# A change to a kernel

A Trainium2 kernel in raw Bass. Each change is traced through the code before it is run; then its result is given, and at the end why.

## The inputs

From the reference program:

~~~python
D_MODEL = 1024
BATCH = 1
SEQ = 1024
DEPTH = 2
CTX_LEN = 256
GRID_W = 64
N_MIXERS = 2
NA_HEADS = 16
NA_HEAD_DIM = D_MODEL // NA_HEADS
NA_WIN_ROWS = 8
NA_WIN_COLS = 16
DIFF_HEADS = 8
DIFF_HEAD_DIM = D_MODEL // (2 * DIFF_HEADS)
ROPE_THETA = 10000.0
Q_BLOCK = 128
N_EXPERTS = 16
N_GROUPS = 4
EXPERTS_PER_GROUP = N_EXPERTS // N_GROUPS
TOP_K = 2
D_EXPERT = 1024
N_MOD = 6
NORM_EPS = 1e-6
N_NA_LAYERS = (DEPTH + 1) // 2
N_DIFF_LAYERS = DEPTH // 2
kernel_name = "hybrid_natten_diffattn_grouped_moe_dit"
_drawn_inputs = setup_inputs
def setup_inputs(seed: int = 0) -> dict:
    key = jax.random.key(seed)
    ks = jax.random.split(key, 19)
    d = D_MODEL
    inv = d ** -0.5
    def normal(k, shape, std):
        return jax.random.normal(k, shape, jnp.float32) * std
    return {
        "x": normal(ks[0], (BATCH, SEQ, d), 1.0),
        "c": normal(ks[1], (BATCH, d), 1.0),
        "ctx": normal(ks[2], (BATCH, CTX_LEN, d), 1.0),
        "c_ctx": normal(ks[3], (d,), 1.0),
        "mod_w": normal(ks[4], (DEPTH, d, N_MOD * d), 0.5 * inv),
        "mod_b": normal(ks[5], (DEPTH, N_MOD * d), 0.02),
        "norm_mix": 1.0 + normal(ks[6], (DEPTH, d), 0.02),
        "norm_ffn": 1.0 + normal(ks[7], (DEPTH, d), 0.02),
        "w_qkv": normal(ks[8], (DEPTH, d, 3 * d), inv),
        "w_o": normal(ks[9], (DEPTH, d, d), inv),
        "na_rpb": normal(ks[10], (N_NA_LAYERS, NA_HEADS, 2 * NA_WIN_ROWS - 1, 2 * NA_WIN_COLS - 1), 0.1),
        "diff_lambda": normal(ks[11], (N_DIFF_LAYERS, 4, DIFF_HEAD_DIM), 0.1),
        "diff_subln": 1.0 + normal(ks[12], (N_DIFF_LAYERS, 2 * DIFF_HEAD_DIM), 0.02),
        "router_w": normal(ks[13], (d, N_EXPERTS), inv),
        "router_b": normal(ks[14], (N_EXPERTS,), 0.01),
        "expert_w_gate": normal(ks[15], (DEPTH, N_EXPERTS, d, D_EXPERT), inv),
        "expert_w_up": normal(ks[16], (DEPTH, N_EXPERTS, d, D_EXPERT), inv),
        "expert_w_down": normal(ks[17], (DEPTH, N_EXPERTS, D_EXPERT, d), D_EXPERT ** -0.5),
        "final_norm": 1.0 + normal(ks[18], (d,), 0.02),
    }
def setup_inputs(seed=0):
    import zlib
    import numpy as np
    out = dict(_drawn_inputs(seed))
    spreads = {}
    factors = {'norm_mix': 3.398, 'na_rpb': 4.908, 'diff_subln': 8.0, 'final_norm': 2.908}
    for name, (base, spread) in spreads.items():
        noise = np.random.default_rng([zlib.crc32(name.encode()), seed]).standard_normal(out[name].shape)
        drawn = base * np.exp(spread * noise) if base else spread * noise
        out[name] = jnp.asarray(drawn.astype(out[name].dtype))
    for name, factor in factors.items():
        out[name] = (out[name] * factor).astype(out[name].dtype)
    return out
~~~

## The kernel

This version passes the check below. Parts that the changes do not touch are left out, as marked.

~~~python
import math
from contextlib import ExitStack
import concourse.bass as bass
import numpy as np
from concourse import mybir
F32 = mybir.dt.float32
I32 = mybir.dt.int32
ACT = mybir.ActivationFunctionType
ALU = mybir.AluOpType
AX = mybir.AxisListType
P = 128
D = 1024
KD = D // P
# ... lines 14 to 18 left out
HALF = 512
# ... lines 20 to 34 left out
NARROW = 64
FIXED = NE - 1
FIRST = (FIXED, FIXED - 1)
REST = (P, NARROW)
RANKS = (tuple(range(FIXED)), (0, 1, 13, 2, 14, *range(3, 13)))
ITEMS = tuple(tuple(r[n] for n in o) for r, o in zip(ROOMS, RANKS))
# ... lines 41 to 45 left out
ROOM_MAX = max(max(r) for r in ROOMS)
ROOM0 = max(r[0] for r in ITEMS)
LAM_INIT = 0.8 - 0.6 * math.exp(-0.3 * (2 - 1))
C_ID, C_TRI, C_ONE, C_PERM = 0, 128, 256, 384
# ... lines 50 to 75 left out
    both = rows[:, None, :, None] & cols.reshape(P, 3, 1, BLOCK_W)
# ... lines 77 to 111 left out
def build(nc, a):
# ... lines 113 to 134 left out
    with top:
# ... lines 136 to 143 left out
        ps = top.enter_context(nc.psum_tensor("ps", [P, 8 * HALF], F32))
        bank = lambda n, c0=0, c1=HALF: ps[:, n * HALF + c0:n * HALF + c1]
        ident = con[:, C_ID:C_ID + P]
# ... lines 147 to 166 left out
        def modulation():
            with ExitStack() as c:
# ... lines 169 to 197 left out
                def _(pe):
# ... lines 199 to 208 left out
                    shift_scale = ident.rearrange("p (q r) -> p q r", r=QUART)[:, :, 0:2]
# ... lines 210 to 239 left out
        def normed(l, mode, T, source, hT=None, rw=None, attn=None, wq=None, w_in=None):
            with ExitStack() as c:
# ... lines 242 to 315 left out
                def _(pe):
# ... lines 317 to 340 left out
                    def transposes(t):
# ... lines 342 to 344 left out
                        for k in range(KD):
                            b = tbank(t) + k // 4
                            m = nc.tensor.transpose(bank(b, (k % 4) * P, (k % 4 + 1) * P), hr[:, t % 3, k * P:(k + 1) * P], ident)
# ... lines 348 to 373 left out
                def _(act):
                    for u in step_range:
# ... lines 376 to 386 left out
                        if mode != "final" and at(u, L_EV):
# ... lines 388 to 391 left out
                            for b in range(on_act(t)):
# ... lines 393 to 398 left out
                                else:
                                    m = nc.scalar.activation(hT[:, 4 * b:4 * b + 4, col(t)], bank(tbank(t) + b).rearrange("p (k n) -> p k n", n=P), ACT.Copy)
# ... lines 401 to 405 left out
                def _(dve):
                    if source == "project":
                        dve.wait_ge(wo_in, 16 * (4 + streams))
                    for u in step_range:
# ... lines 410 to 423 left out
                        if by_column and at(u, L_SC):
# ... lines 425 to 428 left out
                            nc.vector.tensor_scalar(diag[:, t % 2, :], ident, rstd[:, t:t + 1], None, ALU.mult).then_inc(s_sc, 1)
# ... lines 430 to 497 left out
        def neighbourhood(hT, oT, wo_in, wq, w_in):
            with ExitStack() as c:
# ... lines 500 to 533 left out
                NS = len(order)
# ... lines 535 to 556 left out
                r0 = np.cumsum([0] + [rounds(i) for i in range(NS)]).tolist()
                NR = r0[-1]
# ... lines 559 to 625 left out
                def _(pool):
                    pool.sem_inc(s_tab, 1)
# ... lines 628 to 632 left out
                    def tables(g, first):
# ... lines 634 to 642 left out
                        for h in range(2):
                            nc.gpsimd.tensor_tensor(v(tb[:, h, T_EDGE:T_EDGE + NEAR]), back(h),
                                                    con[:, C_EDGE:C_INT].unsqueeze(1).to_broadcast([P, 3, P]), ALU.add).then_inc(s_tab, 1)
# ... lines 646 to 649 left out
                    for n in range(0, rest.shape[1], 16):
                        m = min(16, rest.shape[1] - n)
                        pool.dma_start(rest[:, n:n + m, :], zeros.unsqueeze(1).to_broadcast([P, m, HALF])).then_inc(s_cleared, 16)
# ... lines 653 to 656 left out
                def _(pe):
# ... lines 658 to 697 left out
                    def transposes(g, i, first=False):
                        n = len(near_keys(order[i]))
                        for h in range(2):
                            pe.wait_ge(s_nm, g * 2 * NS + 2 * i + h + 1)
                            for k in range(min(n, 4)):
                                m = nc.tensor.transpose(PT(h)[:, k * P:(k + 1) * P], pb[:, i % 2, h, k * P:(k + 1) * P], ident)
                            m.then_inc(s_T, 1)
                        if n > 4:
                            if not first or i:
                                pe.wait_ge(s_oT, g * NS + i)
                            for h in range(2):
                                m = nc.tensor.transpose(FIFTH[:, h, :], pb[:, i % 2, h, 4 * P:5 * P], ident)
                            m.then_inc(s_T, 1)
                    def values(g, par, i, first):
                        if i == 0:
                            pe.wait_ge(s_v, g * 3 + 3)
                        pe.wait_ge(s_pT, g * NR + r0[i + 1])
# ... lines 715 to 722 left out
                    def modulate(g, i):
                        p = g * NS + i
                        pe.wait_ge(s_pT, g * NR + r0[i + 1] + 1)
# ... lines 726 to 748 left out
                    pe.sem_inc(s_mm, len(EARLY))
# ... lines 750 to 831 left out
                def _(act):
                    def take(par, z, b):
                        kind, c0, w = z
                        if kind == "q":
                            nc.scalar.activation(qT[:, par, c0:c0 + w], bank(b, 0, w), ACT.Copy, scale=SCALE).then_inc(s_qk, 1)
                        else:
                            nc.scalar.activation(kT[:, par, c0:c0 + w], bank(b, 0, w), ACT.Copy).then_inc(s_qk, 1)
# ... lines 839 to 844 left out
                    def take_probs(g, i):
                        n = min(len(near_keys(order[i])), 4)
                        for h in range(2):
                            act.wait_ge(s_T, g * NR + r0[i] + h + 1)
                            nc.scalar.activation(pT[:, h, 0:n * P], PT(h)[:, 0:n * P], ACT.Copy).then_inc(s_pT, 1)
                        if rounds(i) > 2:
                            act.wait_ge(s_T, g * NR + r0[i] + 3)
                            nc.scalar.activation(pT[:, :, 4 * P:5 * P], FIFTH, ACT.Copy).then_inc(s_pT, 1)
# ... lines 853 to 876 left out
        def differential(hT, oT, wo_in, wq, w_in):
            with ExitStack() as c:
# ... lines 879 to 887 left out
                maps = lambda g, t: spare if isinstance(g, int) and g == GROUPS - 1 and t % 2 else pr
# ... lines 889 to 956 left out
                def _(pe):
# ... lines 958 to 1000 left out
                    def transposes(g, t, r):
# ... lines 1002 to 1004 left out
                        for i in range(i0, i1):
                            mm = nc.tensor.transpose(bank(TB(r), (i - i0) * P, (i - i0 + 1) * P), maps(g, t)[0][:, i * P:(i + 1) * P], ident)
# ... lines 1007 to 1014 left out
                    def out_transpose(g, t):
                        pe.wait_ge(s_osb, g * LT + t + 1)
                        nc.tensor.transpose(OT, osb[:, t % 2, :], ident).then_inc(s_oTp, 1)
# ... lines 1018 to 1076 left out
                    pe.sem_inc(s_mm, len(EARLY))
# ... lines 1078 to 1102 left out
                def _(act):
                    act.wait_ge(s_lam, 2)
                    nc.scalar.activation(lams[:, 2:4], lams[:, 0:2], ACT.Exp).then_inc(s_lam, 1)
                    def take(g, par, n, b):
# ... lines 1107 to 1114 left out
                        nc.scalar.activation(dst, bank(b, 0, w), ACT.Copy, scale=SCALE if kind == "q" else 1.0).then_inc(s_qk, 1)
# ... lines 1116 to 1119 left out
                    def take_probs(g, t, r):
                        i0, i1 = rounds[r]
                        act.wait_ge(s_T, (g * LT + t) * NR + r + 1)
                        nc.scalar.activation(pT[:, i0 * P:i1 * P], bank(TB(r), 0, (i1 - i0) * P), ACT.Copy).then_inc(s_pT, 1)
                    def outT(g, t):
                        act.wait_ge(s_oTp, g * LT + t + 1)
                        act.wait_ge(s_lam, 6)
                        nc.scalar.activation(oT[:, bass.ds(g * NTOK + t * P, P)], OT, ACT.Copy, scale=gsub[:, 0:1]).then_inc(s_oT, 1)
# ... lines 1128 to 1164 left out
                def _(dve):
# ... lines 1166 to 1192 left out
                    def maxima(g, t):
                        at = (g * LT + t) * NC
                        for n, (c0, w) in enumerate(pieces):
                            for m in range(2):
                                dve.wait_ge(s_S, at + 2 * n + m + 1)
                                nc.vector.tensor_tensor_reduce(out=maps(g, t)[m][:, c0:c0 + w], in0=S(m, n), in1=zero[:, 0:1].to_broadcast([P, w]),
# ... lines 1199 to 1274 left out
        def experts(l, ring, p_in, token, gate, xg, s_xg):
            FB = D // P
            CM = ROOM_MAX
            F = FIRST[l]
            LASTB = BLOCKS0[l][F]
            NB = -(-CM // P)
            room = lambda j: ITEMS[l][j] if isinstance(j, int) and j < F else REST[l]
            slot = lambda j: SLOT0[l][j] if isinstance(j, int) and j < F else j * P + (SLOT0[l][FIXED] - F * P)
            narrow = lambda j: room(j) == NARROW
            first_block = lambda j: BLOCKS0[l][j] if isinstance(j, int) and j < F else j + (BLOCKS0[l][FIXED] - F)
            blocks = lambda j: [(n * P, min(room(j), (n + 1) * P)) for n in range(-(-room(j) // P))]
            per_round = lambda j: 2 if room(j) <= 256 else 1
            by_rows = lambda j: room(j) <= P
            def before(amounts, rest):
                total = [sum(amounts[:n]) for n in range(F + 1)]
                return lambda j: total[j] if isinstance(j, int) and j <= F else j * rest + (total[F] - F * rest)
            moved = before([16 * len(blocks(j)) for j in range(F)], 16)
            stored = before([16 * (2 if narrow(j) else len(blocks(j))) for j in range(F)], 32 if REST[l] == NARROW else 16)
            narrows = before([int(narrow(j)) for j in range(F)], int(REST[l] == NARROW))
            OLD = F if REST[l] == NARROW else 0
            OLD_ST = 32 * OLD
            halves = before([2 * len(blocks(j)) for j in range(F)], 2)
            turned = before([KD // per_round(j) for j in range(F)], KD // 2)
            turned_back = lambda j: sum(0 if by_rows(n) else KD for n in range(j))
            yrows = lambda j: sum(0 if by_rows(n) else 2 for n in range(j))
            LAST_STEPS = 8
            with ExitStack() as c:
# ... lines 1302 to 1308 left out
                s_ix, s_own, s_part, s_xt, s_xT, s_gu, s_sg, s_a, s_y, s_yT, s_yt, s_yr, s_st, s_go = (sem(c, n) for n in (
# ... lines 1310 to 1313 left out
                s_hid, s_ht, s_pg = sem(c, "hidden_rows"), sem(c, "hidden_transposed"), sem(c, "rows_waited")
                hidb = lambda n: bank((3, 5)[n], 0, 2 * P)
                if l == 1:
                    at_z = rows[:, 2, HALF:HALF + 4]
                    at_zi = slots[:, LT:NT, :].rearrange("p t i -> p (t i)")
                    flat = lambda q, r: ring[:, q, :, :].rearrange("p k f -> p (k f)")[:, r * D:(r + 1) * D]
                    pair = ((x[:, LT, :], x[:, LT + 1, :]), (yr[:, 1, :], yr[:, 2, :]), (xg[:, 1, :], xg[:, 2, :]),
# ... lines 1321 to 1325 left out
                    same = aT[:, 0, P:2 * P]
                    final_row = rows[:, 1, :]
                    s_pair = [sem(c, f"y_in{n}") for n in range(LT)]
                    (s_zero, s_zs, s_nr, s_xz, s_zx, s_zxT, s_zc, s_id, s_sum, s_x, s_ss, s_rs, s_h, s_xs, s_out, s_back, s_my, s_zz,
# ... lines 1330 to 1336 left out
                B0, C0 = len(blocks(0)), room(0)
# ... lines 1338 to 1344 left out
                hi, lo, g4a, g4b, gw = (r(n, T * NG * 2) for n in ("hi", "lo", "g4a", "g4b", "gw"))
                t1, gt = r("t1", T), r("gt", T * 2)
                rb = router_bias
                tot, nch, cend, cbuf, base = (r(n, NE) for n in ("total", "chunks", "end", "endb", "base"))
                cmpb = r("compare", NE * 16)
                key, rank, room_of, slot0, jump, order = (r(n, NE) for n in ("key", "rank", "room", "slot0", "jump", "order"))
                tab = r("table", 64)
                cmpt = r("compare_items", 64 * NE)
                slotf, pastf, first = r("slotf", T * 2), r("pastf", T * 2), r("first_place", T)
                tok = r("tok", NT + P + ROOM0)
                blkf, row = (r(n, 2 * T).rearrange("p (i t) -> p i t", i=2) for n in ("blockf", "row"))
                row_marks = r("at_row", 2 * T * P)
                at_row = row_marks.rearrange("p (n c) -> p n c", c=P)
                at_first = row_marks[:, 0:T * C0].rearrange("p (t c) -> p t c", c=C0)
                spread = 2 * T * 2 * NB_ALL
                at_blk = (yr[:, :, :].rearrange("p b d -> p (b d)")[:, 0:spread] if l == 0 else r("at_block", spread)).rearrange(
                    "p (n w b) -> p n w b", w=2, b=NB_ALL)
                blk = table[:, 0:2 * T].rearrange("p (i t) -> p i t", i=2)
                past = table[:, 2 * T:4 * T]
                s_sig, s_ch, s_cnt, s_pos, s_tok, s_inv, s_idx, s_inv0, s_idx0, s_twice = (sem(c, n) for n in (
                    "rt_sigmoid", "rt_chain", "rt_counted", "rt_ranked", "rt_tok_in", "rt_slots_inverted", "rt_tokens_taken",
                    "rt_first_inverted", "rt_first_taken", "rt_gates_twice"))
                TWICE = bank(7, 0, NB_ALL)
                GX, TOK, GC = bank(5, 0, NB_ALL), bank(5, NB_ALL, 2 * NB_ALL), bank(4, 0, NB_ALL)
                bc = lambda ap, shape: ap.to_broadcast(shape)
                CH_OH, CH_BLK, CH_GATE, CH_FIRST, CH_END, CH_TABLE = [0], [0, 0], [0], [0, 0], [0], [0]
# ... lines 1371 to 1377 stand in the diff
                def _(dve):
                    if OLD:
                        dve.sem_inc(s_hid, 2 * OLD)
                    ch = Steps(dve, s_ch)
                    v = nc.vector
                    TE = lambda z: z[:, 0:W].rearrange("p (t e) -> p t e", e=NE)
                    TGE = lambda z: z[:, 0:W].rearrange("p (t g e) -> p t g e", g=NG, e=EPG)
                    TG = lambda z: z[:, 0:T * NG].rearrange("p (t g) -> p t g", g=NG)
                    TG2 = lambda z: z[:, 0:T * NG * 2].rearrange("p (t g b) -> p t g b", g=NG, b=2)
                    dve.wait_ge(s_sig, 1)
                    ch.then(v.tensor_tensor(TE(sel), TE(sc), bc(rb[:, :].unsqueeze(1), [P, T, NE]), ALU.add))
                    flat_pairs = sel[:, :].rearrange("p (n i) -> p n i", i=2)
                    v.tensor_tensor(lo[:, 0:W // 2], flat_pairs[:, :, 0], flat_pairs[:, :, 1], ALU.min)
                    ch.then(v.tensor_tensor(hi[:, 0:W // 2], flat_pairs[:, :, 0], flat_pairs[:, :, 1], ALU.max))
                    h2 = hi[:, 0:W // 2].rearrange("p (n i) -> p n i", i=2)
                    l2 = lo[:, 0:W // 2].rearrange("p (n i) -> p n i", i=2)
                    N4 = T * NG
                    v.tensor_tensor(g4a[:, 0:N4], h2[:, :, 0], h2[:, :, 1], ALU.max)
                    v.tensor_tensor(g4b[:, 0:N4], h2[:, :, 0], h2[:, :, 1], ALU.min)
                    ch.then(v.tensor_tensor(gw[:, 0:N4], l2[:, :, 0], l2[:, :, 1], ALU.max))
                    ch.then(v.tensor_tensor(g4b[:, 0:N4], g4b[:, 0:N4], gw[:, 0:N4], ALU.max))
                    ch.then(v.tensor_tensor(g4a[:, 0:N4], g4a[:, 0:N4], g4b[:, 0:N4], ALU.add))
                    def first_of_max(dst, src, n, prio):
                        vv = lambda z: z[:, 0:T * n].rearrange("p (t e) -> p t e", e=n)
                        ch.then(v.tensor_reduce(t1[:, :], vv(src), AX.X, ALU.max))
                        ch.then(v.tensor_tensor(vv(dst), vv(src), bc(t1[:, :].unsqueeze(2), [P, T, n]), ALU.is_equal))
                        ch.then(v.tensor_tensor(vv(dst), vv(dst), bc(prio.unsqueeze(1), [P, T, n]), ALU.mult))
                        ch.then(v.tensor_reduce(t1[:, :], vv(dst), AX.X, ALU.max))
                        ch.then(v.tensor_tensor(vv(dst), vv(dst), bc(t1[:, :].unsqueeze(2), [P, T, n]), ALU.is_equal))
# ... lines 1407 to 1427 left out
                    for n, (a0, a1) in enumerate(((0, T // 2), (T // 2, T))):
                        ch.then(v.tensor_tensor(at_first[:, a0:a1, :], bc(first[:, a0:a1].unsqueeze(2), [P, a1 - a0, C0]),
                                                bc(tok[:, NT + P:NT + P + C0].unsqueeze(1), [P, a1 - a0, C0]), ALU.is_equal))
# ... lines 1431 to 1438 left out
                    for n, (r0, r1) in enumerate(blocks(0)):
                        dve.wait_ge(s_inv0, n + 1)
                        v.tensor_copy(token[0:r1 - r0, n:n + 1], bank(5 - n, 0, 1)[0:r1 - r0, :]).then_inc(s_idx0, 1)
# ... lines 1442 to 1450 left out
                    ch.then(v.tensor_tensor(c3, inner(rank[:, :]), outer(con[:, C_RANK + l * NE:C_RANK + (l + 1) * NE]), ALU.is_equal))
                    ch.then(v.tensor_tensor(c3, c3, inner(iota), ALU.mult))
                    ch.then(v.tensor_reduce(order[:, :], c3, AX.X, ALU.add))
                    for dst, c0 in ((room_of, C_ROOM), (slot0, C_SLOT0)):
                        ch.then(v.tensor_tensor(c3, outer(rank[:, :]), inner(iota), ALU.is_equal))
# ... lines 1456 to 1461 left out
                    ch.then(v.scalar_tensor_tensor(out=nch[:, :], in0=rank[:, :], scalar=float(FIXED), in1=nch[:, :], op0=ALU.is_equal, op1=ALU.max))
# ... lines 1463 to 1497 left out
                    def marked(i):
                        ch.then(v.tensor_tensor(at_row[:, i * T:(i + 1) * T, :], bc(n2(row[:, i:i + 1, :]), [P, T, P]),
                                                bc(tok[:, NT:NT + P].unsqueeze(1), [P, T, P]), ALU.is_equal))
                        n = slice(i * T, (i + 1) * T)
                        gated, named = marks[:, 0, n, :], marks[:, 1, n, :]
                        ch.then(v.tensor_tensor(gated, bc(n2(blkf[:, i:i + 1, :]), [P, T, NB_ALL]), bc(blks.unsqueeze(1), [P, T, NB_ALL]), ALU.is_equal))
# ... lines 1504 to 1506 left out
                    def item_tables():
                        ch.then(v.tensor_scalar(nitem[:, :], src[:, NE - 1:NE], float(F), None, ALU.add))
# ... lines 1509 to 1511 left out
                        ch.then(v.tensor_copy(table[:, 0:F], order[:, 0:F]))
                        END = F + RESTS[l] + 1
                        ch.then(v.tensor_scalar(table[:, F:END], tab[:, 0:END - F], float(NE - 1), None, ALU.min))
                        if F < FIXED:
                            ch.then(v.tensor_copy(table[:, 63:64], order[:, F:FIXED]))
# ... lines 1517 to 1529 left out
                    def take_x(j):
                        m = per_round(j)
                        for r in range(KD // m):
                            dve.wait_ge(s_xt, turned(j) + r + 5)
                            nc.vector.tensor_copy(xT[:, r * m:(r + 1) * m, 0:room(j)],
                                                  xtb(r)[:, 0:m * 256 if m > 1 else room(j)].rearrange("p (k c) -> p k c", k=m)[:, :, 0:room(j)]).then_inc(s_xT, 1)
                    def gates(j, b, n, r):
                        if isinstance(j, int):
                            return gate[0:r, n, first_block(j) + b:first_block(j) + b + 1]
                        return own[0:r, n, :]
                    def mixed_rows(j):
                        for b, (r0, r1) in enumerate(blocks(j)):
                            r = r1 - r0
# ... lines 1543 to 1546 left out
                    def gated(j, h, b, r0, r1):
                        r = r1 - r0
# ... lines 1549 to 1556 left out
                    def narrow_item(j):
                        if not isinstance(j, int):
                            dve.wait_ge(s_yr, j * 2)
# ... lines 1560 to 1569 left out
                        take_x(j + 1)
                        hidden_columns(1)
                        if not isinstance(j, int):
                            dve.wait_ge(s_own, j - (F - 1))
                        dve.wait_ge(s_st, OLD_ST + stored(j))
                        dve.wait_ge(s_y, j * 8 + 16)
                        for h in range(2):
                            part = slice(h * NARROW, (h + 1) * NARROW)
                            own_gate = gate[part, 1, first_block(j):first_block(j) + 1] if isinstance(j, int) else own[part, 0, :]
                            nc.vector.scalar_tensor_tensor(out=yr[part, 0, 0:HALF], in0=bank(4)[part], scalar=own_gate,
                                                           in1=rows[part, 0, h * HALF:(h + 1) * HALF], op0=ALU.mult, op1=ALU.mult).then_inc(s_yr, 1)
                    def last_tokens():
                        ch = Steps(dve, s_zc)
                        v = nc.vector
                        own_token = token[:, LASTB:LASTB + 1]
                        ch.then(v.tensor_scalar(at_zi[:, 0:1], own_token, 3, None, ALU.logical_shift_right))
                        ch.then(v.tensor_scalar(at_zi[:, 1:2], own_token, 7, None, ALU.logical_shift_right))
                        ch.then(v.tensor_copy(at_z[:, 0:1], own_token))
                        ch.then(v.tensor_copy(at_z[:, 1:3], at_zi[:, 0:2]))
                        ch.then(v.scalar_tensor_tensor(out=at_z[:, 3:4], in0=at_z[:, 1:2], scalar=float(GRID_W - BLOCK_W), in1=at_z[:, 0:1],
                                                       op0=ALU.mult, op1=ALU.add))
                        ch.then(v.scalar_tensor_tensor(out=at_z[:, 3:4], in0=at_z[:, 2:3], scalar=float(BLOCK_W - GRID_W * GRID_H), in1=at_z[:, 3:4],
                                                       op0=ALU.mult, op1=ALU.add))
                        ch.then(v.tensor_copy(at_zi[:, 2:3], at_z[:, 3:4]))
                    def last_columns():
                        for r in range(4):
                            dve.wait_ge(s_zx, r + 1)
# ... lines 1597 to 1603 stand in the diff
                            nc.vector.tensor_tensor(aT[:, b, 0:P], sg[:, b % 2, 0:P], bank((b % 2) * 2 + 1, 0, P), ALU.mult).then_inc(s_a, 1)
                        def combined(t):
                            dve.wait_ge(s_pair[t], 32)
                            nc.vector.tensor_tensor(pair[t][0], pair[t][0], pair[t][1], ALU.add).then_inc(s_sum, 1)
                            dve.wait_ge(s_sum, t + 1)
                            nc.vector.tensor_tensor(x[:, t, :], x[:, t, :], pair[t][0], ALU.add).then_inc(s_x, 1)
                        def scaled(t):
                            if t == 0:
                                dve.wait_ge(s_nr, 16)
                            dve.wait_ge(s_x, t + 1)
                            dve.wait_ge(s_rs, 2 * t + 2)
                            nc.vector.scalar_tensor_tensor(out=pair[t][0], in0=x[:, t, :], scalar=rstd[:, t:t + 1], in1=final_row,
                                                           op0=ALU.mult, op1=ALU.mult).then_inc(s_h, 1)
                        def gated_rows(h):
                            dve.wait_ge(s_st, OLD_ST + stored(n))
                            dve.wait_ge(s_y, n * 8 + 4 * h + 12)
                            cols = slice(h * HALF, (h + 1) * HALF)
                            nc.vector.scalar_tensor_tensor(out=yr[:, 0, cols], in0=bank(4 + h), scalar=gate[:, 0, LASTB:LASTB + 1],
                                                           in1=rows[:, 0, cols], op0=ALU.mult, op1=ALU.mult).then_inc(s_yr, 1)
                        for b in range(6):
                            product(b)
                        combined(0)
                        product(6)
                        combined(1)
                        product(7)
                        for t in range(2, 5):
                            combined(t)
# ... lines 1631 to 1654 left out
                    def item(j):
                        if narrow(j):
                            return narrow_item(j)
                        C = room(j)
                        if not isinstance(j, int):
                            dve.wait_ge(s_yr, j * 2)
                            nc.vector.tensor_copy(own[:, 0:2 - l, :], gate[:, 0:2 - l, bass.ds(first_block(j), 1)]).then_inc(s_own, 1)
                        for b in range(FB):
                            if isinstance(j, int) and j == 0:
# ... lines 1664 to 1673 left out
                        if l == 1 and j == F - 1:
# ... lines 1675 to 1677 left out
                        if not isinstance(j, int):
                            dve.wait_ge(s_own, j - (F - 1))
                        if not isinstance(j, int) or j:
# ... lines 1681 to 1683 left out
                        for h in range(2):
# ... lines 1685 to 1688 left out
                            for b, (r0, r1) in enumerate(blocks(j)):
                                m = gated(j, h, b, r0, r1)
                            m.then_inc(s_yr, 1)
                    if l == 1:
                        nc.vector.memset(yr[:, 2, :], 0.0).then_inc(s_zero, 1)
                    for j in range(F):
                        item(j)
                        if l == 1 and j == F - 2:
                            last_tokens()
                    n = count(dve)
                    with dve.Fori(F, n) as j:
# ... lines 1700 to 1743 left out
                def gather(pool, j):
                    pool.wait_ge(s_xt, turned(j) + 4)
                    if isinstance(j, int):
                        index = token[:, first_block(j):first_block(j) + len(blocks(j))]
                    else:
                        nc.gpsimd.tensor_copy(idx[:, :], token[:, bass.ds(first_block(j), 1)]).then_inc(s_ix, 1)
                        pool.wait_ge(s_ix, j - F)
                        index = idx
                    pool.sem_inc(s_go, 1)
                    for n, (r0, r1) in enumerate(blocks(j)):
                        nc.gpsimd.indirect_dma_start(out=xg[0:r1 - r0, n, :], out_offset=None, in_=h_dram,
                                                     in_offset=bass.IndirectOffsetOnAxis(index[0:r1 - r0, n:n + 1], 0)).then_inc(s_xg, 16)
                    pool.wait_ge(s_xg, moved(j + 1))
                @block.gpsimd
                def _(pool):
                    pool.wait_ge(s_idx0, B0)
                    for b, (r0, r1) in enumerate(blocks(0)):
                        nc.gpsimd.indirect_dma_start(out=xg[0:r1 - r0, b, :], out_offset=None, in_=h_dram,
                                                     in_offset=bass.IndirectOffsetOnAxis(token[0:r1 - r0, b:b + 1], 0)).then_inc(s_xg, 16)
                    pool.sem_inc(s_xt, 4)
                    pool.wait_ge(s_idx, 1)
                    for j in range(1, F + 1):
                        gather(pool, j)
                        if l == 1 and j == 1:
                            pool.dma_start(final_row, a["final_norm"].partition_broadcast(P)).then_inc(s_nr, 16)
                            pool.wait_ge(s_zero, 1)
                            pool.dma_start(ys[SLOT0[l][F]:SLOT0[l][F] + P, :], yr[:, 2, :]).then_inc(s_zs, 16)
# ... lines 1771 to 1774 left out
                        if l == 1 and j == F - 2:
                            nc.gpsimd.indirect_dma_start(out=xg[:, 1, :], out_offset=None, in_=h_dram,
                                                         in_offset=bass.IndirectOffsetOnAxis(token[:, LASTB:LASTB + 1], 0)).then_inc(s_xz, 16)
                    if l == 1:
                        pool.wait_ge(s_xs, 16 * (LT + 1))
                        pool.wait_ge(s_zc, 4)
# ... lines 1781 to 1785 left out
                    with pool.Fori(F, n) as j:
                        gather(pool, j + 1)
                    if l == 1:
                        def pairs(t):
                            if freed[t]:
                                pool.wait_ge(s_gu, n * 8 + 8 + freed[t])
                                pool.sem_inc(s_go, 1)
# ... lines 1793 to 1802 left out
                        pool.sem_inc(s_go, 1)
                        for t in range(LT):
                            pairs(t)
                        for t in range(LT):
                            if t == 2:
                                pool.wait_ge(s_gu, n * 8 + 16)
                                pool.sem_inc(s_go, 1)
# ... lines 1810 to 1824 left out
                def _(pe):
# ... lines 1826 to 1829 left out
                    for b, (r0, r1) in enumerate(blocks(0)):
                        for t in range(T):
                            if b == 0 and t in (0, T // 2):
                                pe.wait_ge(s_ch, CH_FIRST[t // (T // 2)])
                            m = nc.tensor.matmul(bank(5 - b, 0, 1)[0:r1 - r0, :], at_first[:, t, r0:r1], tok[:, t:t + 1],
                                                 start=t == 0, stop=t == T - 1)
                        m.then_inc(s_inv0, 1)
                    def inverted():
                        pe.wait_ge(s_idx0, B0)
                        for n in range(2 * T):
                            if n % T == 0:
                                pe.wait_ge(s_ch, CH_BLK[n // T])
                            if n % T < LT:
                                m = nc.tensor.matmul(bank(5, 0, 2 * NB_ALL), at_row[:, n, :], at_blk[:, n, :, :].rearrange("p w b -> p (w b)"),
                                                     start=n == 0, stop=n == 2 * T - 1)
                            else:
                                nc.tensor.matmul(bank(4, 0, NB_ALL), at_row[:, n, :], at_blk[:, n, 0, :], start=n == LT, stop=n == 2 * T - 1)
                                m = nc.tensor.matmul(bank(5, NB_ALL, 2 * NB_ALL), at_row[:, n, :], at_blk[:, n, 1, :], start=False, stop=n == 2 * T - 1)
                        m.then_inc(s_inv, 1)
                    if OLD:
                        pe.sem_inc(s_ht, 2 * OLD)
                    pe.sem_inc(s_gu, 8)
                    pe.sem_inc(s_y, 8)
                    def transposes(j, behind_narrow=False):
                        pe.wait_ge(s_xg, moved(j + 1))
                        if not isinstance(j, int):
                            pe.sem_inc(s_pg, 1)
# ... lines 1857 to 1871 stand in the diff
                        for i in range(2):
                            m = nc.tensor.transpose(hidb(n)[:, i * P:(i + 1) * P], yT[:, n, i * P:(i + 1) * P], ident)
                        m.then_inc(s_ht, 1)
                    def narrow_item(j):
                        side = lambda h: slice(h * NARROW, (h + 1) * NARROW)
                        pe.wait_ge(s_xT, turned(j + 1))
                        for n in range(2):
                            for h in range(2):
                                pe.wait_ge(p_in[2 * n + h], j * 32 + 32)
                            for k in range(KD):
                                for h in range(2):
                                    m = nc.tensor.matmul(bank(2 * n)[side(h)], xT[:, k, 0:NARROW], ring[:, 2 * n + h, k, :],
                                                         start=k == 0, stop=k == KD - 1)
                                    if k == KD - 1:
                                        m.then_inc(s_gu, 2)
                        pe.wait_ge(s_yr, j * 2)
                        hidden(j, 0)
                        transposes(j + 1, behind_narrow=True)
                        hidden(j, 1)
                        pe.wait_ge(s_a, j * 8 + 8)
                        for h in range(2):
                            pe.wait_ge(p_in[4 + h], j * 16 + 16)
                        for f in range(FB):
                            for h in range(2):
                                m = nc.tensor.matmul(bank(4)[side(h)], aT[:, f, 0:NARROW], ring[:, 4 + h, f, :],
                                                     start=f == 0, stop=f == FB - 1)
                                if f == FB - 1:
                                    m.then_inc(s_y, 4)
# ... lines 1900 to 1914 stand in the diff
                            if b % 2 == 0:
                                pe.wait_ge(p_in[b // 2], n * 32 + 32)
                            if b >= 2:
                                pe.wait_ge(s_a, n * 8 + b - 1)
                            for w in range(2):
                                for k in range(KD):
                                    m = nc.tensor.matmul(bank((b % 2) * 2 + w, 0, P), ring[:, b // 2, k, w * 256 + (b % 2) * P:w * 256 + (b % 2 + 1) * P],
                                                         xT[:, k, P:2 * P], start=k == 0, stop=k == KD - 1)
                            m.then_inc(s_gu, 1)
                        pe.wait_ge(s_yr, n * 2)
                        pe.wait_ge(s_a, n * 8 + 8)
                        for h in range(2):
                            pe.wait_ge(p_in[4 + h], n * 16 + 16)
                            for f in range(FB):
                                m = nc.tensor.matmul(bank(4 + h), aT[:, f, 0:P], ring[:, 4 + h, f, :], start=f == 0, stop=f == FB - 1)
                            m.then_inc(s_y, 4)
                        pe.wait_ge(s_zc, LAST_STEPS)
                        for h in range(2):
                            pe.wait_ge(s_yr, n * 2 + h + 1)
                            nc.tensor.matmul(bank(6 + h), same, yr[:, 0, h * HALF:(h + 1) * HALF], start=True, stop=True).then_inc(s_my, 1)
                    def item(j):
                        if narrow(j):
                            return narrow_item(j)
                        C = room(j)
                        pe.wait_ge(s_xT, turned(j + 1))
                        for b in range(FB):
                            if b % 2 == 0:
                                pe.wait_ge(p_in[b // 2], j * 32 + 32)
                            if b >= 2:
                                pe.wait_ge(s_a, j * 8 + b - 1)
                            if b == 1 and isinstance(j, int) and 0 < j < F and len(blocks(j - 1)) > 2:
                                pe.wait_ge(s_yr, j * 2)
                            for w in range(2):
                                for k in range(KD):
                                    m = nc.tensor.matmul(gub(j, b, w), ring[:, b // 2, k, w * 256 + (b % 2) * P:w * 256 + (b % 2 + 1) * P],
                                                         xT[:, k, 0:C], start=k == 0, stop=k == KD - 1)
                            m.then_inc(s_gu, 1)
                            if isinstance(j, int) and j == 0:
                                if b == 3:
                                    inverted()
                                elif b == 5 and l == 1:
                                    pe.wait_ge(s_ch, CH_GATE[0])
                                    for h in range(2):
                                        m = nc.tensor.matmul(TWICE[h * NARROW:(h + 1) * NARROW, :], ident[:, 0:NARROW], gate[:, 0, :], start=True, stop=True)
                                        if h:
                                            m.then_inc(s_twice, 1)
                        if isinstance(j, int) and j == 0:
                            pe.wait_ge(s_ch, CH_END[0])
                        transposes(j + 1)
                        if l == 1 and isinstance(j, int) and j == F - 1:
# ... lines 1965 to 1970 stand in the diff
                            for b, (r0, r1) in enumerate(blocks(j)):
                                m = nc.tensor.transpose(bank(rowb[b], o, o + P)[0:r1 - r0], yT[:, d % 2, r0:r1], ident)
                            if d % 4 == 3:
                                m.then_inc(s_yt, 1)
# ... lines 1975 to 1980 stand in the diff
                                for f in range(FB):
                                    m = nc.tensor.matmul(bank(4 + h)[0:C], aT[:, f, 0:C], ring[:, 4 + h, f, :],
                                                         start=f == 0, stop=f == FB - 1)
# ... lines 1984 to 1989 stand in the diff
                                pe.wait_ge(p_in[4 + d // 4], j * 16 + 16)
                            for f in range(FB):
                                m = nc.tensor.matmul(yb(j, d), ring[:, 4 + d // 4, f, (d % 4) * P:(d % 4 + 1) * P], aT[:, f, 0:C],
                                                     start=f == 0, stop=f == FB - 1)
                            m.then_inc(s_y, 1)
                            if d:
                                back(d - 1)
                        back(KD - 1)
                    transposes(0)
                    for j in range(F):
                        item(j)
                    n = count(pe)
                    with pe.Fori(F, n) as j:
                        item(j)
                    if l == 1:
                        last_item()
                @block.scalar
                def _(act):
                    nc.scalar.activation(sc[:, :], bank(7, 0, W), ACT.Sigmoid).then_inc(s_sig, 1)
                    if OLD:
                        act.sem_inc(s_st, OLD_ST)
                    def narrow_item(j):
                        for n in range(2):
                            act.wait_ge(s_gu, j * 8 + 4 * n + 12)
                            nc.scalar.activation(sg[:, n, 0:2 * P], bank(2 * n, 0, 2 * P), ACT.Silu).then_inc(s_sg, 4)
                        act.wait_ge(s_yr, j * 2 + 2)
                        for h in range(2):
                            act.dma_start(ys[bass.ds(slot(j), NARROW), h * HALF:(h + 1) * HALF],
                                          yr[h * NARROW:(h + 1) * NARROW, 0, 0:HALF]).then_inc(s_st, 16)
                    def item(j):
                        if narrow(j):
                            return narrow_item(j)
                        C = room(j)
                        for b in range(FB):
                            act.wait_ge(s_gu, j * 8 + b + 9)
                            nc.scalar.activation(sg[:, b % 2, 0:C], gub(j, b, 0), ACT.Silu).then_inc(s_sg, 1)
                        for d in range(0 if by_rows(j) else KD):
                            act.wait_ge(s_y, j * 8 + d + 9)
                            nc.scalar.activation(yT[:, d % 2, 0:C], yb(j, d), ACT.Copy).then_inc(s_yT, 1)
                        act.wait_ge(s_yr, j * 2 + 2)
                        for b, (r0, r1) in enumerate(blocks(j)):
                            act.dma_start(ys[bass.ds(slot(j) + r0, r1 - r0), :], yr[0:r1 - r0, b, :]).then_inc(s_st, 16)
                    m = per_round(0)
# ... lines 2033 to 2039 stand in the diff
                    n = count(act)
                    with act.Fori(F, n) as j:
                        item(j)
                    if l == 1:
                        def silu(b):
                            act.wait_ge(s_gu, n * 8 + b + 9)
                            nc.scalar.activation(sg[:, b % 2, 0:P], bank((b % 2) * 2, 0, P), ACT.Silu).then_inc(s_sg, 1)
                        def square(t):
                            act.wait_ge(s_x, t + 1)
                            nc.scalar.activation(pair[t][1], x[:, t, :], ACT.Square, accum_out=ss[:, t:t + 1]).then_inc(s_ss, 1)
                        for b in range(6):
                            silu(b)
                        for t in range(LT):
                            if t + 6 < FB:
                                silu(t + 6)
                            square(t)
                        act.wait_ge(s_zz, 2)
                        nc.scalar.activation(zjunk, zrow, ACT.Square, accum_out=ss[:, LT:LT + 1]).then_inc(s_zss, 1)
                    act.wait_ge(s_st, OLD_ST + stored(n))
                    act.sem_inc(s_go, 1)
        x = sb(top, "x_res", [P, NT, D])
        X_LOADS = ((0, 2), (2, 5), (5, LT), (LT, NT))
        s_xin = [sem(top, f"x_in{n}") for n in range(len(X_LOADS))]
        def load_x(sp, n):
            for t in range(*X_LOADS[n]):
                if t < LT:
# ... lines 2066 to 2069 left out
        for l in range(2):
# ... lines 2071 to 2080 left out
            with ExitStack() as c:
# ... lines 2082 to 2085 left out
                xg = sb(c, "gathered", [P, -(-ROOM_MAX // P), D])
                s_xg = sem(c, "x_gathered")
                experts(l, ring, p_in, token, gate, xg, s_xg)
# ... lines 2089 to 2114 left out
~~~

## The check

Each version is built for the chip and then run in the instruction-level simulator with its race detector on. The run must end, and the outputs must be finite and agree with the reference within bounds. A version can fail by a data race, a semaphore race, a deadlock, NaN or inf, wrong values, a read of memory that it has not written, or a refusal by the build. The simulator fills memory that was never written with NaN and refuses most reads of bytes that still belong to an earlier tile.

## Change 1, to the kernel above

~~~diff
--- before.py
+++ after.py
@@ -1371,7 +1371,7 @@
                 block = c.enter_context(nc.Block())
                 gub = lambda j, b, w: bank((b % 2) * 2 + w, 0, room(j))
                 yb = lambda j, d: bank(4 + d % 2, 0, room(j))
-                xtb = lambda r: bank(r % 2)
+                xtb = lambda r, head=False: bank(r % 4 if head else (0, 1, 6, 7)[r % 4])
                 rowb = (6, 7, 3)
                 count = lambda eng: eng.value_load(nitem[0:1, 0:1], min_val=F + 1, max_val=F + RESTS[l])
                 @block.vector
@@ -1597,7 +1597,7 @@
                             nc.vector.tensor_copy(xT[:, 2 * r:2 * r + 2, P:2 * P],
                                                   xtb(r)[:, 0:512].rearrange("p (k c) -> p k c", k=2)[:, :, 0:P]).then_inc(s_zxT, 1)
                         dve.wait_ge(s_id, 1)
-                        nc.vector.tensor_scalar(same, bank(7, 0, P), at_z[:, 0:1], None, ALU.is_equal).then_inc(s_zc, 1)
+                        nc.vector.tensor_scalar(same, bank(2, 0, P), at_z[:, 0:1], None, ALU.is_equal).then_inc(s_zc, 1)
                     def last_item():
                         def product(b):
                             dve.wait_ge(s_sg, n * 8 + b + 1)
@@ -1857,15 +1857,16 @@
                         m = per_round(j)
                         if (not isinstance(j, int) or j) and not behind_narrow:
                             pe.wait_ge(s_a, j * 8 - 1)
+                        if (not isinstance(j, int) or j > 1) and not behind_narrow:
+                            pe.wait_ge(s_yr, j * 2 - 2)
+                        head = isinstance(j, int) and j == 0
                         for r in range(KD // m):
-                            if r >= 2:
-                                pe.wait_ge(s_xT, turned(j) + r - 1)
-                                if not isinstance(j, int) and narrow(j):
-                                    pe.sem_inc(s_pg, 1)
+                            if r >= 4:
+                                pe.wait_ge(s_xT, turned(j) + r - 3)
                             for k in range(r * m, (r + 1) * m):
                                 o = (k % m) * 256
                                 for b, (r0, r1) in enumerate(blocks(j)):
-                                    t = nc.tensor.transpose(xtb(r)[:, o + r0:o + r1], xg[0:r1 - r0, b, k * P:(k + 1) * P], ident[0:r1 - r0, 0:r1 - r0])
+                                    t = nc.tensor.transpose(xtb(r, head)[:, o + r0:o + r1], xg[0:r1 - r0, b, k * P:(k + 1) * P], ident[0:r1 - r0, 0:r1 - r0])
                             t.then_inc(s_xt, 1)
                     def hidden(j, n):
                         pe.wait_ge(s_hid, 2 * OLD + narrows(j) * 2 + n + 1)
@@ -1900,15 +1901,13 @@
                     def last_transposes():
                         pe.wait_ge(s_xz, 16)
                         for r in range(4):
-                            if r < 2:
-                                pe.wait_ge(s_xT, turned(F) + r + 3)
-                            else:
-                                pe.wait_ge(s_zxT, r - 1)
+                            pe.wait_ge(s_xT, turned(F) + r + 1)
                             for k in (2 * r, 2 * r + 1):
                                 m = nc.tensor.transpose(xtb(r)[:, (k % 2) * 256:(k % 2) * 256 + P], xg[:, 1, k * P:(k + 1) * P], ident)
                             m.then_inc(s_zx, 1)
+                    def last_along():
                         pe.wait_ge(s_zc, 3)
-                        nc.tensor.matmul(bank(7, 0, P), at_z[:, 0:1].to_broadcast([P, P]), ident, start=True, stop=True).then_inc(s_id, 1)
+                        nc.tensor.matmul(bank(2, 0, P), at_z[:, 0:1].to_broadcast([P, P]), ident, start=True, stop=True).then_inc(s_id, 1)
                     def last_item():
                         pe.wait_ge(s_xT, turned(n + 1))
                         for b in range(FB):
@@ -1965,6 +1964,8 @@
                             last_transposes()
                         def back(d):
                             pe.wait_ge(s_yT, turned_back(j) + d + 1)
+                            if d == 0:
+                                pe.wait_ge(s_xT, turned(j + 2))
                             if d == 4:
                                 pe.wait_ge(s_yr, j * 2 + 1)
                             o = (d % 4) * P
@@ -1975,6 +1976,8 @@
                         pe.wait_ge(s_a, j * 8 + 8)
                         if not isinstance(j, int) or j:
                             pe.wait_ge(s_yr, j * 2)
+                        if l == 1 and isinstance(j, int) and j == F - 1:
+                            last_along()
                         if by_rows(j):
                             for h in range(2):
                                 pe.wait_ge(p_in[4 + h], j * 16 + 16)
@@ -1984,6 +1987,7 @@
                                 m.then_inc(s_y, 4)
                             if l == 1 and isinstance(j, int) and j == F - 1:
                                 pe.wait_ge(s_zxT, 4)
+                                pe.wait_ge(s_zc, LAST_STEPS)
                             return
                         for d in range(KD):
                             if d % 4 == 0:
@@ -2033,7 +2037,7 @@
                     for q in range(KD // m):
                         act.wait_ge(s_xt, q + 5)
                         nc.scalar.activation(xT[:, q * m:(q + 1) * m, 0:room(0)],
-                                             xtb(q)[:, 0:m * 256 if m > 1 else room(0)].rearrange("p (k c) -> p k c", k=m)[:, :, 0:room(0)], ACT.Copy).then_inc(s_xT, 1)
+                                             xtb(q, True)[:, 0:m * 256 if m > 1 else room(0)].rearrange("p (k c) -> p k c", k=m)[:, :, 0:room(0)], ACT.Copy).then_inc(s_xT, 1)
                     for j in range(F):
                         item(j)
                     act.wait_ge(s_ch, CH_TABLE[0])
~~~

### Trace

1. Hunks in order.
   - `xtb(r, head)`: transposes of gathered rows move from banks 0,1 to 0,1,6,7; the head uses 0..3.
   - `same` reads bank 2 instead of 7.
   - `transposes`: new wait on `s_yr`, ring depth 4, two `s_pg` increments per narrow item removed.
   - `last_transposes`: new `s_xT` wait, `s_zxT` wait removed; `last_along` split off, with its output in bank 2.
   - `back(0)` waits on `s_xT` at `turned(j + 2)`.
   - `last_along()` is called after the `s_a` and `s_yr` waits.
   - New PE wait on `s_zc` at `LAST_STEPS`.
   - ACT's head copy passes `True`.

2. Ring arithmetic. For `m` = 2 there are 4 rounds, one per bank, and `r >= 4` never fires. For `m` = 1 there are 8 rounds; round 4 reuses the bank of round 0 and waits for `s_xT` at `turned(j) + 1`, the copy of round 0. Round 7 waits for `turned(j) + 4`, the copy of round 3. `take_x` waits for `turned(j) + r + 5`; the 4 from `pool.sem_inc(s_xt, 4)` makes that the end of round r. The reader calls `xtb(r)` for j of at least 1, as the writer does. Counts and banks agree.

3. Head. `transposes(0)` writes banks 0..3 and ACT reads `xtb(q, True)`, the same banks. Item 0's gate matmuls rewrite them only behind `pe.wait_ge(s_xT, turned(j + 1))`. The first-token matmuls use `bank(5 - b)`, which could reach bank 3 with three blocks. DVE copies those values under `s_idx0`, and the pool gathers only after `s_idx0`; the head transposes wait for `s_xg`. That closes it. The banks of the counting matmuls are in left-out lines.

4. Banks 0 and 1 for an ordinary item. `transposes(j + 1)` waits for `s_a` at 8(j+1) - 1, so products 0..6 of item j are done. Product 6 is the last reader of banks 0,1, and its wait on `s_sg` covers the Silu. Product 7 lives in banks 2,3, which the non-head ring avoids. Closed.

5. Do banks 6,7 still hold row transposes of item j-1? `rowb = (6, 7, 3)` is written by `back` and read by DVE before its `s_yr` increments, two per item. `transposes(j + 1)` waits for `s_yr` at 2(j+1) - 2 = 2j, meaning items 0..j-1 are finished. For argument 2 that is 2, item 0 finished. For argument 1 no earlier item exists. For the layer-0 loop at j = 15 the value is 30, items 0..14. DVE reaches those increments from PE work issued in the previous item, so the wait cannot hold itself up.

6. The reverse direction: `back` of item j writes 6,7 after `transposes(j + 1)` wrote them. `back(0)` waits for `s_xT` at `turned(j + 2)`, all copies of items 0..j+1. At j = F-1 `turned(F + 1)` takes the formula with one further `rest`, which is correct. Can this deadlock? The earlier code already made PE wait for DVE's `take_x(j + 1)` before `back`, through its rounds of 2 and up, and `take_x` is one uninterrupted function. It therefore already precedes DVE's reads of `back`. No cycle.

7. Bank 7 at item 0. `TWICE` is written in bank 7 at b == 5 in layer 1, and round 3 of `transposes(1)` now writes bank 7. PE first waits for `CH_END[0]` and for `s_a` at 7. The DVE read of `TWICE` is in left-out lines. The printed order puts both waits ahead of the write; whether they cover that read cannot be shown here. The Sigmoid of bank 7 precedes the whole routing chain, which starts with `dve.wait_ge(s_sig, 1)`.

8. Narrow items (layer 1, F = 14). `behind_narrow` skips the `s_a` and `s_yr` waits. PE has already waited for `s_yr` at `j * 2`, so item j-1's reads of banks 6,7 are finished. Its matmuls waited for `s_xT` at `turned(j + 1)`, so the previous copies out of 0,1,6,7 are finished. Bank 0 held gate/up of n = 0; `hidden(j, 0)` waits for the first `s_hid` step of the item before its own transposes. The wait in the previous item on bank 2 or 3 is not involved, because the ring does not touch them. `hidb` uses 3 and 5, the output uses 4. A middle trip and the last have the same relations; the first trip j = 14 also has the last rows, which steps 10 and 12 take.

9. Removed `s_pg` increments. No printed line waits on `s_pg`; its printed use is an increment after a wait, like `s_go`. The remaining loop increment stays. Any waiter would be in left-out lines, so no fault follows from print.

10. Last rows in layer 1. `last_transposes` follows `transposes(14)`. Round r waits for `s_xT` at `turned(F) + r + 1`, exactly the copy of item 14's round r out of the same bank (narrow, four rounds). `last_columns` then reads `xtb(r)` behind `s_zx`. All four rounds can proceed without `s_zxT`, since each has its own bank. The loop's next writes to these banks come after `pe.wait_ge(s_zxT, 4)`. `last_item` later writes 6,7 only after `s_xT` at `turned(n + 1)`.

11. Does `last_along` meet a bank conflict or a cycle? It writes bank 2 after `s_a` at `j * 8 + 8`, so product 7 and its Silu are done with banks 2,3. On DVE, the layer-1 branch for `j == F - 1` stands after the loop over b, so those eight products are issued before any wait on `s_id`. PE also needs `s_yr` at `j * 2`, which comes from the previous DVE item. The cycle suspicion closes. `at_z[:, 0:1]` is written by the third step of `last_tokens`, matching `s_zc` at 3, and DVE runs it after item F-2.

12. Bank 2 is rewritten by the first narrow item's second gate/up group. `last_tokens` has seven `ch.then` calls and the `same` compare is the eighth, so `pe.wait_ge(s_zc, LAST_STEPS)` covers the DVE read. The wait sits in the `by_rows` branch, beside the `s_zxT` wait that the earlier code relied on for the same item. The wait is reachable: DVE's compare needs only `s_id`, issued earlier on PE. The size of that item's room is in left-out lines.

13. Legality. A transpose into banks 6,7 has the same shape as before: two 256-column parts or one room, within 512 fp32. The Trainium skill's PSUM page lets a matmul output take one bank, and DVE may read PSUM with one PSUM input, which `same` has. Same bank and quadrant by two engines at once is a collision by that page; steps 4 to 12 separate the pairs that they name by a semaphore, apart from the unseen read of step 7.

14. Weighing. No printed access is left unordered and no wait lacks its increments. The riskiest new access is round 2 or 3 of `transposes(j + 1)` into banks 6,7, closed by `pe.wait_ge(s_yr, j * 2 - 2)` before it and `pe.wait_ge(s_xT, turned(j + 2))` after it. Residual doubt is the `TWICE` read in bank 7 and a hidden waiter on `s_pg`. The forecast is a pass.

Verdict before the run: it passes the check (chance of passing: 80 in 100).

### Result

The version passed the check. It also gave the right result on a Trainium2 chip.

## Why change 1 passed

A near version failed with a data race:

~~~text
PsumBankConflict: PSUM bank conflict (core 0): PE WRITE(ps) and the earlier DVE READ(ps) both use PSUM bank 2, partitions 0-31, and nothing orders them: the earlier instruction is DVE instruction #3147 and engine PE is only synchronized with DVE instructions through #3146.
[cut]
~~~

From that version to this one:

~~~diff
--- before.py
+++ after.py
@@ -1988,4 +1988,5 @@
                             if l == 1 and isinstance(j, int) and j == F - 1:
                                 pe.wait_ge(s_zxT, 4)
+                                pe.wait_ge(s_zc, LAST_STEPS)
                             return
                         for d in range(KD):
~~~

The easiest place to break is bank 2, the new home of the compare in `last_columns`: DVE reads `bank(2, 0, P)` to make `same`. The next PE writes to that bank come from the first narrow item in the loop, whose second group goes to `bank(2 * n)[side(h)]` with `n` = 1, so bank 2.

PE leaves the item `F - 1` through the `by_rows` branch. `pe.wait_ge(s_zxT, 4)` orders PE only behind the four column copies. The compare comes after them on DVE and signals `s_zc`, not `s_zxT`. `last_tokens` gives seven `s_zc` steps and the compare gives the eighth, so `pe.wait_ge(s_zc, LAST_STEPS)` with `LAST_STEPS = 8` covers it.

The near version lacks that one line. Its message reports a PE write against a DVE read in bank 2, with PE synchronized through #3146 and the read at #3147. Likely #3146 is the fourth copy and #3147 the compare; the printed part of the message does not name the source lines.

Before the change the compare read bank 7, and the same `s_zc` wait in `last_item` stood before the write to `bank(6 + h)`.

The deciding rule is the Trainium skill's PSUM page: two engines in one bank and quadrant must be ordered by a semaphore. The message applies it to partitions 0-31.

The trace in hindsight. The forecast was right. Step 12 decided it: it counted seven `ch.then` calls plus the compare as the eighth, and found the wait ahead of the narrow item's second group in bank 2. Step 14 named banks 6 and 7 as the riskiest access, while the near run broke in bank 2, which step 12 had closed.

The trace named four points that rested on left-out lines: the banks of the counting matmuls in step 3, the `TWICE` read in step 7, a hidden waiter on `s_pg` in step 9, and the room of item `F - 1` in step 12. The pass in the simulator settles the first three there. The near fix, placed in the `by_rows` branch, shows that item `F - 1` takes it.

To carry over. When a PSUM scratch result moves to another bank, find the next writer of the new bank and check that its wait covers the last reader, not only an earlier instruction on the same engine.
